# Reordering the expert-boundary work (combine, one-hot transpose, weight splits) across the PE, ACT and DVE streams of the MoE loop

A Trainium2 kernel in raw Bass, reviewed for correctness before it was run.

## The reference

~~~python
import jax, jax.numpy as jnp
from jax import lax
import numpy as np
D_MODEL = 1024
BATCH = 1
SEQ = 256
DEPTH = 2
N_MIXERS = 4
RMS_EPS = 1e-6
LN_EPS = 1e-5
MLA_HEADS = 16
MLA_Q_RANK = 384
MLA_KV_RANK = 256
MLA_NOPE = 64
MLA_ROPE = 32
MLA_V = 64
ROPE_BASE = 10000.0
Q_BLOCK = 128
LRU_WIDTH = D_MODEL
LRU_HEADS = 8
LRU_HEAD_DIM = LRU_WIDTH // LRU_HEADS
CONV_WIDTH = 4
LRU_C = 8.0
POOL_WINDOWS = (2, 4, 8, 16)
POOL_GROUP = D_MODEL // len(POOL_WINDOWS)
GMLP_WIDTH = D_MODEL
GMLP_GROUPS = 4
GMLP_GROUP_DIM = GMLP_WIDTH // GMLP_GROUPS
GMLP_CHUNK = 128
D_FF = 3584
N_EXPERTS = 8
TOP_K = 2
MOE_BLOCK = 256
kernel_name = "hybrid_interleaved_mla_rglru_pool_gmlp_moe"
def _count(m, period):
    return len(range(m, DEPTH, period))
def rmsnorm(x, g):
    xf = x.astype(jnp.float32)
    y = xf * lax.rsqrt(jnp.mean(xf * xf, axis=-1, keepdims=True) + RMS_EPS)
    return (y * g.astype(jnp.float32)).astype(x.dtype)
def layernorm(x, g, b):
    xf = x.astype(jnp.float32)
    mu = jnp.mean(xf, axis=-1, keepdims=True)
    var = jnp.mean(jnp.square(xf - mu), axis=-1, keepdims=True)
    y = (xf - mu) * lax.rsqrt(var + LN_EPS)
    return (y * g.astype(jnp.float32) + b.astype(jnp.float32)).astype(x.dtype)
def apply_rope(x, cos, sin):
    half = x.shape[-1] // 2
    x1 = x[..., :half].astype(jnp.float32)
    x2 = x[..., half:].astype(jnp.float32)
    return jnp.concatenate([x1 * cos - x2 * sin, x2 * cos + x1 * sin], axis=-1).astype(x.dtype)
def mla_mixer(h, positions, w_in, q_norm, kv_norm, w_uq, w_ukv, w_o):
    B, S, _ = h.shape
    lat = h @ w_in
    c_q, c_kv, k_rope = jnp.split(lat, [MLA_Q_RANK, MLA_Q_RANK + MLA_KV_RANK], axis=-1)
    c_q = rmsnorm(c_q, q_norm)
    c_kv = rmsnorm(c_kv, kv_norm)
    q = (c_q @ w_uq).reshape(B, S, MLA_HEADS, MLA_NOPE + MLA_ROPE)
    q_nope, q_rope = q[..., :MLA_NOPE], q[..., MLA_NOPE:]
    kv = (c_kv @ w_ukv).reshape(B, S, MLA_HEADS, MLA_NOPE + MLA_V)
    k_nope, v = kv[..., :MLA_NOPE], kv[..., MLA_NOPE:]
    half = MLA_ROPE // 2
    inv_freq = ROPE_BASE ** (-jnp.arange(half, dtype=jnp.float32) / half)
    ang = positions.astype(jnp.float32)[..., None] * inv_freq
    cos, sin = jnp.cos(ang), jnp.sin(ang)
    q_rope = apply_rope(q_rope, cos[:, :, None, :], sin[:, :, None, :])
    k_rope = apply_rope(k_rope, cos, sin)
    scale = (MLA_NOPE + MLA_ROPE) ** -0.5
    nb = S // Q_BLOCK
    qn = q_nope.reshape(B, nb, Q_BLOCK, MLA_HEADS, MLA_NOPE).transpose(1, 0, 2, 3, 4)
    qr = q_rope.reshape(B, nb, Q_BLOCK, MLA_HEADS, MLA_ROPE).transpose(1, 0, 2, 3, 4)
    key_pos = jnp.arange(S)
    def block(args):
        qn_b, qr_b, b_idx = args
        s = (jnp.einsum('bqhd,bkhd->bhqk', qn_b, k_nope)
             + jnp.einsum('bqhr,bkr->bhqk', qr_b, k_rope)).astype(jnp.float32) * scale
        q_pos = b_idx * Q_BLOCK + jnp.arange(Q_BLOCK)
        mask = key_pos[None, :] <= q_pos[:, None]
        s = jnp.where(mask, s, -jnp.inf)
        p = jax.nn.softmax(s, axis=-1).astype(v.dtype)
        return jnp.einsum('bhqk,bkhd->bqhd', p, v)
    o = lax.map(block, (qn, qr, jnp.arange(nb)))
    o = o.transpose(1, 0, 2, 3, 4).reshape(B, S, MLA_HEADS * MLA_V)
    return o @ w_o
def rglru_mixer(h, w_in, conv_w, conv_b, w_a, b_a, w_x, b_x, lam, w_out):
    B, S, _ = h.shape
    gate_br, x_br = jnp.split(h @ w_in, 2, axis=-1)
    gate_br = jax.nn.gelu(gate_br)
    xc = lax.conv_general_dilated(
        x_br, conv_w.reshape(CONV_WIDTH, 1, LRU_WIDTH).astype(x_br.dtype),
        window_strides=(1,), padding=[(CONV_WIDTH - 1, 0)],
        dimension_numbers=('NWC', 'WIO', 'NWC'), feature_group_count=LRU_WIDTH) + conv_b
    xh = xc.reshape(B, S, LRU_HEADS, LRU_HEAD_DIM)
    r = jax.nn.sigmoid((jnp.einsum('bshi,hij->bshj', xh, w_a).reshape(B, S, LRU_WIDTH) + b_a).astype(jnp.float32))
    i_g = jax.nn.sigmoid((jnp.einsum('bshi,hij->bshj', xh, w_x).reshape(B, S, LRU_WIDTH) + b_x).astype(jnp.float32))
    log_a = -LRU_C * r * jax.nn.softplus(-lam.astype(jnp.float32))
    a = jnp.exp(log_a)
    mult = jnp.sqrt(-jnp.expm1(2.0 * log_a))
    b = mult * (i_g * xc.astype(jnp.float32))
    def combine(left, right):
        a_l, b_l = left
        a_r, b_r = right
        return a_l * a_r, a_r * b_l + b_r
    _, hs = lax.associative_scan(combine, (a, b), axis=1)
    y = hs.astype(h.dtype) * gate_br
    return y @ w_out
def pool_mixer(h, w_grp, scale):
    B, S, D = h.shape
    hf = h.astype(jnp.float32)
    cs = jnp.pad(jnp.cumsum(hf, axis=1), ((0, 0), (1, 0), (0, 0)))
    t = jnp.arange(S)
    groups = []
    for g, w in enumerate(POOL_WINDOWS):
        c = cs[..., g * POOL_GROUP:(g + 1) * POOL_GROUP]
        upper = c[:, 1:]
        lower = jnp.pad(c[:, :S + 1 - w], ((0, 0), (w - 1, 0), (0, 0)))
        count = jnp.minimum(t + 1, w).astype(jnp.float32)[None, :, None]
        groups.append((upper - lower) / count - hf[..., g * POOL_GROUP:(g + 1) * POOL_GROUP])
    pooled = jnp.stack(groups, axis=2).astype(h.dtype)
    out = jnp.einsum('bsgc,gcd->bsgd', pooled, w_grp).reshape(B, S, D)
    return out * scale
def gmlp_mixer(h, w_in, ln_g, ln_b, w_s, b_s, w_out):
    B, S, _ = h.shape
    z = jax.nn.gelu(h @ w_in)
    u, v = jnp.split(z, 2, axis=-1)
    v = layernorm(v, ln_g, ln_b)
    nc = S // GMLP_CHUNK
    vg = v.reshape(B, nc, GMLP_CHUNK, GMLP_GROUPS, GMLP_GROUP_DIM)
    causal = jnp.tril(jnp.ones((GMLP_CHUNK, GMLP_CHUNK), dtype=bool))
    ws = jnp.where(causal[None], w_s, jnp.zeros_like(w_s))
    v2 = jnp.einsum('gts,bnsgc->bntgc', ws, vg) + b_s.T[:, :, None]
    v2 = v2.reshape(B, S, GMLP_WIDTH)
    return (u * v2) @ w_out
def swiglu(h, w_gate, w_up, w_down):
    return (jax.nn.silu(h @ w_gate) * (h @ w_up)) @ w_down
def moe_swiglu(h, w_router, w_gate, w_up, w_down):
    B, S, D = h.shape
    T = B * S
    A = T * TOP_K
    xt = h.reshape(T, D)
    logits = (xt @ w_router).astype(jnp.float32)
    top_val, top_idx = lax.top_k(logits, TOP_K)
    gates = jax.nn.softmax(top_val, axis=-1)
    exp_flat = top_idx.reshape(A)
    tok_flat = jnp.arange(A, dtype=jnp.int32) // TOP_K
    gate_flat = gates.reshape(A)
    order = jnp.argsort(exp_flat)
    exp_sorted = exp_flat[order]
    tok_sorted = tok_flat[order]
    gate_sorted = gate_flat[order]
    sizes = jnp.bincount(exp_flat, length=N_EXPERTS)
    starts = jnp.cumsum(sizes) - sizes
    padded = (sizes + MOE_BLOCK - 1) // MOE_BLOCK * MOE_BLOCK
    pad_end = jnp.cumsum(padded)
    pad_start = pad_end - padded
    dest = pad_start[exp_sorted] + (jnp.arange(A) - starts[exp_sorted])
    n_blocks = -(-(A + N_EXPERTS * (MOE_BLOCK - 1)) // MOE_BLOCK)
    P = n_blocks * MOE_BLOCK
    buf = jnp.zeros((P, D), h.dtype).at[dest].set(xt[tok_sorted])
    block_start = jnp.arange(n_blocks) * MOE_BLOCK
    block_expert = jnp.minimum(jnp.sum(pad_end[None, :] <= block_start[:, None], axis=1), N_EXPERTS - 1)
    def expert_block(args):
        xb, e = args
        return swiglu(xb, w_gate[e], w_up[e], w_down[e])
    out = lax.map(expert_block, (buf.reshape(n_blocks, MOE_BLOCK, D), block_expert)).reshape(P, D)
    contrib = out[dest] * gate_sorted[:, None].astype(out.dtype)
    y = jnp.zeros((T, D), h.dtype).at[tok_sorted].add(contrib)
    return y.reshape(B, S, D)
def setup_inputs(seed: int = 0) -> dict:
    key = jax.random.key(seed)
    ks = iter(jax.random.split(key, 40))
    def nrm(shape, fan_in):
        return jax.random.normal(next(ks), shape, jnp.float32) * fan_in ** -0.5
    def gain(shape):
        return 1.0 + 0.02 * jax.random.normal(next(ks), shape, jnp.float32)
    def bias(shape):
        return 0.02 * jax.random.normal(next(ks), shape, jnp.float32)
    n_mla, n_lru, n_pool, n_gmlp = (_count(m, N_MIXERS) for m in range(N_MIXERS))
    n_dense, n_moe = _count(0, 2), _count(1, 2)
    D = D_MODEL
    x = jax.random.normal(next(ks), (BATCH, SEQ, D), jnp.float32)
    positions = jnp.broadcast_to(jnp.arange(SEQ, dtype=jnp.int32)[None, :], (BATCH, SEQ))
    inp = {
        "x": x,
        "positions": positions,
        "norm_mix": gain((DEPTH, D)),
        "norm_ffn": gain((DEPTH, D)),
        "norm_final": gain((D,)),
        "mla_w_in": nrm((n_mla, D, MLA_Q_RANK + MLA_KV_RANK + MLA_ROPE), D),
        "mla_q_norm": gain((n_mla, MLA_Q_RANK)),
        "mla_kv_norm": gain((n_mla, MLA_KV_RANK)),
        "mla_w_uq": nrm((n_mla, MLA_Q_RANK, MLA_HEADS * (MLA_NOPE + MLA_ROPE)), MLA_Q_RANK),
        "mla_w_ukv": nrm((n_mla, MLA_KV_RANK, MLA_HEADS * (MLA_NOPE + MLA_V)), MLA_KV_RANK),
        "mla_w_o": nrm((n_mla, MLA_HEADS * MLA_V, D), MLA_HEADS * MLA_V),
        "lru_w_in": nrm((n_lru, D, 2 * LRU_WIDTH), D),
        "lru_conv_w": nrm((n_lru, CONV_WIDTH, LRU_WIDTH), CONV_WIDTH),
        "lru_conv_b": bias((n_lru, LRU_WIDTH)),
        "lru_w_a": nrm((n_lru, LRU_HEADS, LRU_HEAD_DIM, LRU_HEAD_DIM), LRU_HEAD_DIM),
        "lru_b_a": bias((n_lru, LRU_WIDTH)),
        "lru_w_x": nrm((n_lru, LRU_HEADS, LRU_HEAD_DIM, LRU_HEAD_DIM), LRU_HEAD_DIM),
        "lru_b_x": bias((n_lru, LRU_WIDTH)),
    }
    u = jax.random.uniform(next(ks), (n_lru, LRU_WIDTH), jnp.float32, 0.9, 0.999)
    a0 = u ** (1.0 / LRU_C)
    inp["lru_lam"] = jnp.log(a0) - jnp.log1p(-a0)
    inp.update({
        "lru_w_out": nrm((n_lru, LRU_WIDTH, D), LRU_WIDTH),
        "pool_w_grp": nrm((n_pool, len(POOL_WINDOWS), POOL_GROUP, POOL_GROUP), POOL_GROUP),
        "pool_scale": gain((n_pool, D)),
        "gmlp_w_in": nrm((n_gmlp, D, 2 * GMLP_WIDTH), D),
        "gmlp_ln_g": gain((n_gmlp, GMLP_WIDTH)),
        "gmlp_ln_b": bias((n_gmlp, GMLP_WIDTH)),
        "gmlp_w_s": nrm((n_gmlp, GMLP_GROUPS, GMLP_CHUNK, GMLP_CHUNK), GMLP_CHUNK),
        "gmlp_b_s": gain((n_gmlp, GMLP_GROUPS, GMLP_CHUNK)),
        "gmlp_w_out": nrm((n_gmlp, GMLP_WIDTH, D), GMLP_WIDTH),
        "ffn_w_gate": nrm((n_dense, D, D_FF), D),
        "ffn_w_up": nrm((n_dense, D, D_FF), D),
        "ffn_w_down": nrm((n_dense, D_FF, D), D_FF),
        "moe_w_router": nrm((n_moe, D, N_EXPERTS), D),
        "moe_w_gate": nrm((n_moe, N_EXPERTS, D, D_FF), D),
        "moe_w_up": nrm((n_moe, N_EXPERTS, D, D_FF), D),
        "moe_w_down": nrm((n_moe, N_EXPERTS, D_FF, D), D_FF),
    })
    return inp
def reference(x, positions, norm_mix, norm_ffn, norm_final,
              mla_w_in, mla_q_norm, mla_kv_norm, mla_w_uq, mla_w_ukv, mla_w_o,
              lru_w_in, lru_conv_w, lru_conv_b, lru_w_a, lru_b_a, lru_w_x, lru_b_x, lru_lam, lru_w_out,
              pool_w_grp, pool_scale,
              gmlp_w_in, gmlp_ln_g, gmlp_ln_b, gmlp_w_s, gmlp_b_s, gmlp_w_out,
              ffn_w_gate, ffn_w_up, ffn_w_down,
              moe_w_router, moe_w_gate, moe_w_up, moe_w_down):
    h = x
    for i in range(DEPTH):
        m, j = i % N_MIXERS, i // N_MIXERS
        hn = rmsnorm(h, norm_mix[i])
        if m == 0:
            mix = mla_mixer(hn, positions, mla_w_in[j], mla_q_norm[j], mla_kv_norm[j],
                            mla_w_uq[j], mla_w_ukv[j], mla_w_o[j])
        elif m == 1:
            mix = rglru_mixer(hn, lru_w_in[j], lru_conv_w[j], lru_conv_b[j], lru_w_a[j], lru_b_a[j],
                              lru_w_x[j], lru_b_x[j], lru_lam[j], lru_w_out[j])
        elif m == 2:
            mix = pool_mixer(hn, pool_w_grp[j], pool_scale[j])
        else:
            mix = gmlp_mixer(hn, gmlp_w_in[j], gmlp_ln_g[j], gmlp_ln_b[j], gmlp_w_s[j],
                             gmlp_b_s[j], gmlp_w_out[j])
        h = h + mix
        hn = rmsnorm(h, norm_ffn[i])
        k = i // 2
        if i % 2 == 0:
            h = h + swiglu(hn, ffn_w_gate[k], ffn_w_up[k], ffn_w_down[k])
        else:
            h = h + moe_swiglu(hn, moe_w_router[k], moe_w_gate[k], moe_w_up[k], moe_w_down[k])
    return rmsnorm(h, norm_final)
_drawn_inputs = setup_inputs
def setup_inputs(seed=0):
    import zlib
    import numpy as np
    out = dict(_drawn_inputs(seed))
    spreads = {}
    factors = {'norm_final': 8.962, 'mla_q_norm': 8.0, 'lru_b_a': 26.805, 'lru_b_x': 15.789}
    for name, (base, spread) in spreads.items():
        noise = np.random.default_rng([zlib.crc32(name.encode()), seed]).standard_normal(out[name].shape)
        drawn = base * np.exp(spread * noise) if base else spread * noise
        out[name] = __import__('jax').numpy.asarray(drawn.astype(out[name].dtype))
    for name, factor in factors.items():
        out[name] = (out[name] * factor).astype(out[name].dtype)
    return out
~~~

## The kernel before

This version passed the check below.

Parts that the change does not touch are left out, as marked.

~~~python
from contextlib import ExitStack
import numpy as np
import concourse.bass as bass
from concourse import mybir
F32 = mybir.dt.float32
F32R = mybir.dt.float32r
BF16 = mybir.dt.bfloat16
I32 = mybir.dt.int32
ALU = mybir.AluOpType
ACT = mybir.ActivationFunctionType
AX = mybir.AxisListType.X
P = 128
BANK = 512
BIG = 3.0e38
ROUND = 1.5 * 2.0 ** 23
RMS_EPS = 1e-6
def trunk(nc, x, positions, norm_mix, norm_ffn, norm_final, mla_w_in, mla_q_norm, mla_kv_norm,
          mla_w_uq, mla_w_ukv, mla_w_o, lru_w_in, lru_conv_w, lru_conv_b, lru_w_a, lru_b_a,
          lru_w_x, lru_b_x, lru_lam, lru_w_out, ffn_w_gate, ffn_w_up, ffn_w_down, moe_w_router,
          moe_w_gate, moe_w_up, moe_w_down, out):
    T, D = x.shape[1], x.shape[2]
    TT, KT = T // P, D // P
    QR, KVR = mla_q_norm.shape[1], mla_kv_norm.shape[1]
    LAT = mla_w_in.shape[2]
    ROPE = LAT - QR - KVR
    HALF = ROPE // 2
    HEADS, V = 16, 64
    NOPE = V
    QK = NOPE + ROPE
    SCALE = float(QK) ** -0.5
    F = ffn_w_gate.shape[2]
    E = moe_w_router.shape[2]
    STEPS = F // BANK
    SLOT_TOKENS = P
    SLOTS = 6
    UNIT = 2048
    CONV = lru_conv_w.shape[1]
    assert T == 256 and D == 1024 and F % BANK == 0 and LAT == 672
    with ExitStack() as ctx:
        def sb(stack, name, shape, dt):
            return stack.enter_context(nc.sbuf_tensor(name, shape, dt))
        def sem(name):
            return ctx.enter_context(nc.semaphore(name))
# ... lines 44 to 58 left out
        psum = ctx.enter_context(nc.psum_tensor("psum", [P, 8, BANK], F32))
# ... lines 60 to 131 left out
        Q_BANKS = [(4, 5, 6), (0, 1, 2)]
        KV_BANKS = [(3, 7, 4, 5), (6, 0, 1, 2)]
        decay = gain_lru.rearrange("p (c t) -> p c t", t=T)
        drive = x_br[:, :, CONV - 1:]
        CB, BA, LAM = 32, 40, 56
# ... lines 137 to 144 left out
        FFN_BASE = 2
        LRU_BASE = FFN_BASE + STEPS
        MOE_BASE = [LRU_BASE + (13 - s + SLOTS - 1) // SLOTS for s in range(SLOTS)]
# ... lines 148 to 243 left out
        xg_lo_s = sem("xg_lo_s")
        ohT_ps = sem("ohT_ps")
        ohT_ready = sem("ohT_ready")
        mg_ps = sem("mg_ps")
# ... lines 248 to 255 left out
        y_lo_s = sem("y_lo_s")
        comb_ps = sem("comb_ps")
        added = sem("added")
        out_ready = sem("out_ready")
# ... lines 260 to 264 left out
        W_IN, W_UQ, W_UKV, W_O = 0, 3, 6, 8
        UQ, UKV = mla_w_uq.shape[2], mla_w_ukv.shape[2]
        IN_TILES = [(0, 3), (3, 3), (6, 2)]
# ... lines 268 to 271 left out
        L_X, L_AX, L_G, L_OUT = 0, 4, 5, 9
# ... lines 273 to 282 left out
        def unit(t, s, b):
            return t[:, s, 0:UNIT // b * b].rearrange("p (a b) -> p a b", b=b)
        def load(sp, use, src):
            s, n = use
            if not isinstance(n, int) or n > 1:
                sp.wait_ge(lo_done[s], n - 1)
            a, b = src.shape[1], src.shape[2]
            dst = raw[:, s, 0:a * b].rearrange("p (a b) -> p a b", b=b)
            sp.dma_start(dst, src).then_inc(landed[s], 16)
        def split_hi(act, use, width=UNIT):
            s, n = use
            act.wait_ge(landed[s], n * 16)
            if not isinstance(n, int) or n > 1:
                act.wait_ge(used[s], n - 1)
            act.activation(w_hi[:, s, 0:width], raw[:, s, 0:width], ACT.Copy).then_inc(hi_done[s], 1)
        def split_lo(eng, use, width=UNIT):
            s, n = use
            eng.wait_ge(hi_done[s], n)
            eng.tensor_tensor(w_lo[:, s, 0:width], raw[:, s, 0:width], w_hi[:, s, 0:width].bitcast(F32),
                              ALU.subtract).then_inc(lo_done[s], 1)
        def ready(pe, use):
            s, n = use
            pe.wait_ge(lo_done[s], n)
        def product(pe, out_ap, terms, start=True, stop=True, marks=()):
            marks = dict(marks)
            for n, (sh, sl, mh, ml) in enumerate(terms):
                first, last = start and n == 0, stop and n == len(terms) - 1
                lone = dict(skip_group_check=True) if not (start and stop) else {}
                pe.matmul(out_ap, sh, mh, start=first, stop=False, **lone)
                pe.matmul(out_ap, sh, ml, start=False, stop=False, **lone)
# ... lines 313 to 497 left out
        def _(act):
            def copy(dst, src):
                return act.activation(dst, src, ACT.Copy)
            for n in range(W_IN, W_UQ):
                split_hi(act, mla_use(n), IN_TILES[n][1] * LAT)
            xT_high(act, 0, xTh_mla)
            for n in range(W_UQ, W_UKV):
                split_hi(act, mla_use(n), UQ)
            act.wait_ge(angles, 1)
            act.activation(trig[:], red[:], ACT.Sin).then_inc(trig_ready, 1)
# ... lines 508 to 514 left out
            for n in range(W_UKV, W_O):
                split_hi(act, mla_use(n), UKV)
            for t in range(TT):
                for b, n in enumerate([4, 1]):
# ... lines 519 to 529 left out
            for n in range(W_O, W_O + 2):
                split_hi(act, mla_use(n))
            for t in range(TT):
                for b in (0, 1):
# ... lines 534 to 538 left out
            for n in range(W_O + 2, W_O + 4):
                split_hi(act, mla_use(n))
            def qk_copy(h):
                act.wait_ge(qkT_ps, h + 1)
# ... lines 543 to 565 left out
            for s in (0, 1):
                split_hi(act, (s, FFN_BASE + 1))
            act.wait_ge(sp_in, 1)
            act.activation(sp_t[:, 0], sp_t[:, 1], ACT.Exp, scale=-1.0).then_inc(sp_exp, 1)
            xT_high(act, 1, xTh_ffn)
            for s in (2, 3):
                split_hi(act, (s, FFN_BASE + 1))
            with act.Fori(0, STEPS) as i:
                split_hi(act, (4, i + FFN_BASE + 1))
                act.wait_ge(fg_ps, i + 1)
                act.activation(hid_f[:, 0], psum[:, 0], ACT.Tanh, scale=0.5).then_inc(f_tanh, 1)
                split_hi(act, (5, i + FFN_BASE + 1))
                act.wait_ge(used[1], i + FFN_BASE + 1)
                act.activation(hid_f[:, 1], psum[:, 2], ACT.Tanh, scale=0.5).then_inc(f_tanh, 1)
                for t in range(TT):
                    act.wait_ge(fT_ps, i * TT + t + 1)
                    copy(hTh_f[:, t], psum[:, 2 * t].rearrange("p (a b) -> p a b", b=P)).then_inc(fT_hi, 1)
                    for s in (2 * t, 2 * t + 1):
                        split_hi(act, (s, i + FFN_BASE + 2))
            s_ax = lru_use(L_AX)
            act.wait_ge(wx_landed, 16)
            split_hi(act, s_ax)
            xT_high(act, 2, xTh_lru)
            split_hi(act, lru_use(L_G))
            def x_copy(c):
                s, n = lru_use(L_X + c // 2)
# ... lines 592 to 616 left out
            SPLITS = {2: L_G + 1, 4: L_G + 2, 6: L_G + 3, 8: L_OUT, 9: L_OUT + 1, 10: L_OUT + 2}
            for i in range(KT + 3):
                if i < KT:
                    x_copy(i)
                if 0 <= i - 1 < KT:
                    xc_high(i - 1)
                if 0 <= i - 3 < KT:
                    sigmoids(i - 3)
                if i in SPLITS:
                    split_hi(act, lru_use(SPLITS[i]))
            for h in range(2):
                s4 = slice(4 * h, 4 * h + 4)
                act.wait_ge(log_a, 4 * h + 4)
                act.activation(states[:, s4], decay[:, s4], ACT.Tanh, scale=-1.0).then_inc(a_ready, 1)
                act.activation(decay[:, s4], decay[:, s4], ACT.Exp).then_inc(a_ready, 1)
            for c in range(4):
                gate_out(c, ACT.Copy)
            for h in range(2):
                act.wait_ge(mult_in, 4 * h + 4)
                act.activation(states[:, 4 * h:4 * h + 4], states[:, 4 * h:4 * h + 4],
                               ACT.Sqrt).then_inc(mult_ready, 1)
            gate_out(4, ACT.Gelu_apprx_tanh)
            act.wait_ge(gate_copied, 4)
            act.activation(gate_br[:, 0:4], gate_br[:, 0:4], ACT.Gelu_apprx_tanh).then_inc(gelu_ready, 1)
            gate_out(5, ACT.Gelu_apprx_tanh)
            split_hi(act, lru_use(L_OUT + 3))
            gate_out(6, ACT.Gelu_apprx_tanh)
            gate_out(7, ACT.Gelu_apprx_tanh)
            act.wait_ge(y_ready, 1)
            copy(xTh_lru[:, 0:4, :], states[:, 0:4, :]).then_inc(yT_hi, 1)
            act.wait_ge(y_ready, 2)
            copy(xTh_lru[:, 4:8, :], states[:, 4:8, :]).then_inc(yT_hi, 1)
            for s in (1, 2):
                split_hi(act, (s, MOE_BASE[s] + 1))
            act.wait_ge(wr_in, 16)
            copy(wr_hi[:], wr[:]).then_inc(wr_hi_s, 1)
            split_hi(act, (0, MOE_BASE[0] + 1))
            xT_high(act, 3, xTh_moe)
            split_hi(act, (3, MOE_BASE[3] + 1))
            act.wait_ge(logit_ps, 1)
            copy(logits_T[:], psum[0:E, 4, 0:T]).then_inc(logit_copied, 1)
            for t in range(TT):
                copy(xn_hi[:, t], xn_moe[:, t]).then_inc(xnh_ready, 1)
            act.wait_ge(top_diff, 1)
            act.activation(rs[:, 3], rs[:, 2], ACT.Exp).then_inc(top_exp, 1)
            act.wait_ge(plan_ready, 1)
            n_pass = act.value_load(n_pass_i[0:1, 0:1], min_val=1, max_val=2)
            def xg_high(n):
                for b in range(2):
                    act.wait_ge(gather_ps, n * 2 + (b - 1))
                    copy(xg_hi[:, 4 * b:4 * b + 4, :],
                         psum[:, 6 + b].rearrange("p (a b) -> p a b", b=P)).then_inc(xg_hi_s, 1)
            def onehot_T_copy(n):
                act.wait_ge(ohT_ps, n)
                copy(onehot_T[:], psum[:, 1, 256:512].rearrange("p (a b) -> p a b", b=P)).then_inc(ohT_ready, 1)
            def use(s, step):
                return s, step + (MOE_BASE[s] + 1)
            def step_work(step, more=True, first=None, last=None):
                if first is not None:
                    act.wait_ge(used[5], use(5, step)[1] - 1)
                    for b in range(2):
                        copy(y_hi[:, b * BANK:(b + 1) * BANK], psum[:, 4 + b]).then_inc(y_hi_s, 1)
                split_hi(act, use(4, step))
                act.wait_ge(mg_ps, step + 1)
                act.activation(hid_m[:, 0:256], psum[:, 0, 0:256], ACT.Tanh, scale=0.5).then_inc(m_tanh, 1)
                split_hi(act, use(5, step))
                act.wait_ge(used[1], use(1, step)[1])
                act.activation(hid_m[:, 256:512], psum[:, 2, 0:256], ACT.Tanh, scale=0.5).then_inc(m_tanh, 1)
                for b in range(2):
                    if b == 1 and more:
                        for s in (0, 1):
                            split_hi(act, use(s, step + 1))
                    act.wait_ge(mT_ps, step * 2 + (b + 1))
                    copy(hTh_m[:, 2 * b:2 * b + 2],
                         psum[:, 2 * b, 256:512].rearrange("p (a b) -> p a b", b=P)).then_inc(mT_hi, 1)
                if first is not None:
                    onehot_T_copy(first + 2)
                if last is not None:
                    xg_high(last + 2)
                if more:
                    for s in (2, 3):
                        split_hi(act, use(s, step + 1))
            def expert_work(p, e, more):
                step, count = p * (E * STEPS) + e * STEPS, p * (E + 1) + e
                step_work(step, first=count)
                with act.Fori(1, STEPS - 1) as j:
                    step_work(step + j)
                step_work(step + (STEPS - 1), more=more, last=count)
            with act.Fori(0, n_pass) as p:
                xg_high(p * (E + 1) + 1)
                onehot_T_copy(p * (E + 1) + 1)
                with act.Fori(0, E - 1) as e:
                    expert_work(p, e, True)
                expert_work(p, E - 1, False)
                act.wait_ge(used[5], use(5, p * (E * STEPS))[1] + (E * STEPS - 1))
                for b in range(2):
                    copy(y_hi[:, b * BANK:(b + 1) * BANK], psum[:, 4 + b]).then_inc(y_hi_s, 1)
                with act.If(n_pass > p + 1):
                    for s in range(4):
                        split_hi(act, use(s, p * (E * STEPS) + E * STEPS))
        @block.tensor
        def _(pe):
            pe.wait_ge(const, 1)
            transpose_tokens(pe, 0, xn_mla)
            pe.wait_ge(xT_lo, 4)
            for t in range(TT):
                if t == 1:
                    pe.wait_ge(cols_ready, 1)
                    pe.transpose(psum[:, 0, 0:TT], pos_f, ident[0:TT, 0:TT]).then_inc(rows_ps, 1)
                    pe.transpose(psum[:, 1, 0:64], rows[0:64, :], ident[0:64, 0:64]).then_inc(rows_ps, 1)
                for b, (c0, c1) in enumerate([(0, BANK), (BANK, LAT)]):
                    terms, marks = [], {}
                    last = t == TT - 1 and b == 1
                    for n, (k0, nk) in enumerate(IN_TILES):
                        if t == 0 and b == 0:
                            ready(pe, mla_use(n))
                        s = mla_use(n)[0]
                        for a in range(nk):
                            tok = slice(t * P, (t + 1) * P)
                            terms.append((xTh_mla[:, k0 + a, tok], xTl_mla[:, k0 + a, tok],
                                          unit(w_hi, s, LAT)[:, a, c0:c1], unit(w_lo, s, LAT)[:, a, c0:c1]))
                        if last:
                            marks[len(terms) - 1] = used[s]
                    if not last:
                        marks[len(terms) - 1] = lat_ps
                    product(pe, psum[:, 4 + 2 * t + b, 0:c1 - c0], terms, marks=marks)
            pe.wait_ge(cols_ready, 3)
            for t in range(TT):
                pe.wait_ge(c_ready, t + 1)
                for b, n in enumerate([4, 1]):
                    for a in range(n):
                        col = (4 * b + a) * P
                        mm = pe.transpose(psum[:, 2 * t + b, a * P:(a + 1) * P],
                                          latent[:, t, col:col + P], ident[:])
                    mm.then_inc(c_ps, 1)
            def up_projection(first, tiles, k0, banks, done):
                for t in range(TT):
                    pe.wait_ge(c_lo_s, 2 * (t + 1))
                    for b, bank in enumerate(banks[t]):
                        terms, marks = [], {}
                        last = t == TT - 1 and b == len(banks[t]) - 1
                        for a in range(tiles):
                            s = mla_use(first + a)[0]
                            if t == 0 and b == 0:
                                ready(pe, mla_use(first + a))
                            tok = slice(t * P, (t + 1) * P)
                            cols = slice(b * BANK, (b + 1) * BANK)
                            terms.append((c_hi[:, k0 + a, tok], c_lo[:, k0 + a, tok], w_hi[:, s, cols], w_lo[:, s, cols]))
                            if last:
                                marks[a] = used[s]
                        if not last:
                            marks[tiles - 1] = done
                        for sm, n in BANK_FREE.get((first, t, b), ()):
                            pe.wait_ge(sm, n)
                        product(pe, psum[:, bank], terms, marks=marks)
            BANK_FREE = {
# ... lines 773 to 817 left out
            for i in range(HEADS + 4):
# ... lines 819 to 824 left out
                if i < HEADS:
                    transpose_qk(i)
            def out_projection(use, first, hT, lT, done, rest=None):
                for t in range(TT):
                    for b in range(2):
                        terms, marks = [], {}
                        last = t == TT - 1 and b == 1
                        for a in range(KT):
                            s = use(first + a // 2)[0]
                            if t == 0 and b == 0 and a % 2 == 0:
                                ready(pe, use(first + a // 2))
                            tok, cols = slice(t * P, (t + 1) * P), slice(b * BANK, (b + 1) * BANK)
                            terms.append((hT[:, a, tok], lT[:, a, tok], unit(w_hi, s, D)[:, a % 2, cols],
                                          unit(w_lo, s, D)[:, a % 2, cols]))
                            if last and a % 2 == 1:
                                marks[a] = used[s]
                        if not last:
                            marks[KT - 1] = done
                        if t == 0 and b == 0 and rest is not None:
                            product(pe, psum[:, 0], terms[0:4], stop=False)
                            pe.wait_ge(*rest)
# ... lines 846 to 923 left out
            pe.wait_ge(yT_lo, 1)
            pe.wait_ge(ri_ready, 2 * KT)
            out_projection(lru_use, L_OUT, xTh_lru, xTl_lru, out_ps, rest=(yT_lo, 2))
            transpose_tokens(pe, 3, xn_moe)
            pe.wait_ge(xT_lo, 16)
            pe.wait_ge(wr_lo_s, 1)
            product(pe, psum[0:E, 4, 0:T], [(wr_hi[:, a], wr_lo[:, a], xTh_moe[:, a], xTl_moe[:, a])
                                            for a in range(KT)], marks={KT - 1: logit_ps})
            pe.wait_ge(logit_copied, 1)
            for t in range(TT):
                mm = pe.transpose(psum[:, 5, t * E:(t + 1) * E], logits_T[:, t * P:(t + 1) * P], ident[0:E, 0:E])
            mm.then_inc(logit_ps, 1)
            pe.wait_ge(mask_ready, 1)
            pe.wait_ge(moe_const, 6)
            sel = rt[:, 6]
            pe.matmul(psum[:, 6, 0:E], before[:], sel[:, 0], start=True, stop=True)
            pe.matmul(psum[:, 6, E:2 * E], before[:], sel[:, 1], start=True, stop=False)
            pe.matmul(psum[:, 6, E:2 * E], ones[:], sel[:, 0], start=False, stop=True)
            pe.matmul(psum[:, 6, 2 * E:3 * E], ones[:], sel[:, 0], start=True, stop=False)
            pe.matmul(psum[:, 6, 2 * E:3 * E], ones[:], sel[:, 1], start=False, stop=True).then_inc(rank_ps, 1)
            pe.wait_ge(plan_ready, 1)
            n_pass = pe.value_load(n_pass_i[0:1, 0:1], min_val=1, max_val=2)
            pe.wait_ge(xn_lo_ready, TT)
            def gather(n):
                pe.wait_ge(onehot_ready, n * 2)
                for b in range(2):
                    for a in range(4):
                        kt = 4 * b + a
                        for t in range(TT):
                            cols = slice(kt * P, (kt + 1) * P)
                            o = psum[:, 6 + b, a * P:(a + 1) * P]
                            pe.matmul(o, xn_hi[:, t, cols], onehot[:, t], start=t == 0, stop=False)
                            mm = pe.matmul(o, xn_lo[:, t, cols], onehot[:, t], start=False, stop=t == TT - 1)
                    mm.then_inc(gather_ps, 1)
            def transpose_onehot():
                for t in range(TT):
                    mm = pe.transpose(psum[:, 1, 256 + t * P:256 + (t + 1) * P], onehot[:, t].bitcast(F32), ident[:])
                mm.then_inc(ohT_ps, 1)
            def use(s, step):
                return s, step + (MOE_BASE[s] + 1)
            def expert_step(step, first=None, last=None):
                def half_layer(w, f, bank, marks):
                    if f == 0:
                        for s in (2 * w, 2 * w + 1):
                            ready(pe, use(s, step))
                    cols = slice(f * 256, (f + 1) * 256)
                    product(pe, psum[:, bank, 0:256], [
                        (xg_hi[:, a], xg_lo[:, a], unit(w_hi, 2 * w + a // 4, BANK)[:, a % 4, cols],
                         unit(w_lo, 2 * w + a // 4, BANK)[:, a % 4, cols]) for a in range(KT)], marks=marks)
                def transpose_hidden(f):
                    pe.wait_ge(m_hid, step * 2 + (f + 1))
                    for a in range(2):
                        mm = pe.transpose(psum[:, 2 * f, 256 + a * P:256 + (a + 1) * P],
                                          hid_m[:, (2 * f + a) * P:(2 * f + a + 1) * P], ident[:])
                    mm.then_inc(mT_ps, 1)
                def down(f, b, marks):
                    product(pe, psum[:, 4 + b], [
                        (hTh_m[:, 2 * f + a], hTl_m[:, 2 * f + a],
                         unit(w_hi, 4 + f, D)[:, a, b * BANK:(b + 1) * BANK],
                         unit(w_lo, 4 + f, D)[:, a, b * BANK:(b + 1) * BANK]) for a in range(2)],
                        start=False, stop=False, marks=marks)
                half_layer(0, 0, 0, {KT - 1: mg_ps})
                half_layer(1, 0, 1, {KT - 1: mu_ps})
                if first is not None:
                    combine(first, 0)
                half_layer(0, 1, 2, {3: used[0], 7: used[1]})
                if first is not None:
                    combine(first, 1)
                transpose_hidden(0)
                if first is not None:
                    transpose_onehot()
                half_layer(1, 1, 3, {3: used[2], 7: used[3]})
                if first is not None:
                    for b in range(2):
                        pe.matmul(psum[:, 4 + b, 0:P], zeros[:], zeros[:], start=True, stop=False,
                                  skip_group_check=True)
                if last is not None:
                    pe.wait_ge(added, last * 4 + 5)
                    gather(last + 2)
                ready(pe, use(4, step))
                pe.wait_ge(mT_lo, step * 2 + 1)
                down(0, 0, {})
                transpose_hidden(1)
                down(0, 1, {1: used[4]})
                ready(pe, use(5, step))
                pe.wait_ge(mT_lo, step * 2 + 2)
                down(1, 0, {})
                down(1, 1, {1: used[5]})
            def combine(count, t):
                if t == 0:
                    pe.wait_ge(y_lo_s, count * 2 + 2)
                    pe.wait_ge(ohT_ready, count + 1)
                    pe.wait_ge(xg_lo_s, count * 2 + 2)
                else:
                    pe.wait_ge(added, count * 4 + 3)
                for b in range(2):
                    cols = slice(b * BANK, (b + 1) * BANK)
                    pe.matmul(psum[:, 6 + b], onehot_T[:, t], y_hi[:, cols], start=True, stop=False)
                    pe.matmul(psum[:, 6 + b], onehot_T[:, t], y_lo[:, cols], start=False,
                              stop=True).then_inc(comb_ps, 1)
            with pe.Fori(0, n_pass) as p:
                pe.wait_ge(added, p * (4 * (E + 1)) + 1)
                for b in range(2):
                    for a in range(4):
                        pe.matmul(psum[:, 4 + b, a * P:(a + 1) * P], zeros[:], zeros[:], start=True, stop=True)
                gather(p * (E + 1) + 1)
                transpose_onehot()
                with pe.Fori(0, E) as e:
                    count, step = p * (E + 1) + e, p * (E * STEPS) + e * STEPS
                    pe.wait_ge(xg_lo_s, count * 2 + 2)
                    pe.wait_ge(ohT_ready, count + 1)
                    expert_step(step, first=count)
                    with pe.Fori(1, STEPS - 1) as j:
                        expert_step(p * (E * STEPS) + e * STEPS + j)
                    expert_step(step + (STEPS - 1), last=count)
                for t in range(TT):
                    combine(p * (E + 1) + E, t)
        @block.vector
        def _(dve):
            links = [0]
            var_count = [0]
            def link(ins):
                links[0] += 1
                ins.then_inc(link_s, 1)
                dve.wait_ge(link_s, links[0])
                return ins
            def inverse_rms(n, src, scratch, width, at=0):
                for i in range(n):
                    link(dve.tensor_tensor_reduce(scratch[i], src[i], src[i], 1.0, 0.0, ALU.mult, ALU.add,
                                                  sumsq[:, at + i:at + i + 1]))
                s = slice(at, at + n)
                link(dve.tensor_scalar(rstd[:, s], sumsq[:, s], 1.0 / width, RMS_EPS, ALU.mult, ALU.add))
                dve.sem_inc(var_ready, 1)
                var_count[0] += 1
                dve.wait_ge(rstd_ready, var_count[0])
            def norm(t, xn, gain, arrived, done=xn_ready):
                inverse_rms(1, [res[:, t]], [xn[:, t]], D, at=t)
                dve.wait_ge(arrived, 16)
                dve.scalar_tensor_tensor(out=xn[:, t], in0=res[:, t], scalar=rstd[:, t:t + 1], in1=gain[:],
                                         op0=ALU.mult, op1=ALU.mult).then_inc(done, 1)
# ... lines 1064 to 1322 left out
            link(dve.tensor_scalar(rs[:, 4], rs[:, 3], 1.0, None, ALU.add))
            link(dve.reciprocal(rs[:, 4], rs[:, 4]))
            link(dve.tensor_tensor(rs[:, 5], rs[:, 3], rs[:, 4], ALU.mult))
            link(dve.tensor_tensor(rt[:, 5], rt[:, 2], spread(rs[:, 4]), ALU.mult))
            link(dve.tensor_tensor(rt[:, 7], rt[:, 4], spread(rs[:, 5]), ALU.mult))
            link(dve.memset(gates[:, :, 0:1], 0.0))
            link(dve.tensor_tensor(gates[:, :, 1:E + 1], rt[:, 5], rt[:, 7], ALU.add))
            dve.wait_ge(rank_ps, 1)
            ranks = psum[:, 6, 0:2 * E].rearrange("p (t e) -> p t e", e=E)
            link(dve.scalar_tensor_tensor(out=rt[:, 1], in0=ranks, scalar=1.0, in1=rt[:, 6], op0=ALU.add,
                                          op1=ALU.mult))
            link(dve.tensor_scalar(key[:, :, 0:E], rt[:, 1], -1.0, None, ALU.add))
            link(dve.tensor_reduce(rs[:, 6, 0:1], psum[:, 6, 2 * E:3 * E], AX, ALU.max))
            dve.tensor_scalar(n_pass_i[:], rs[0:1, 6, 0:1], float(SLOT_TOKENS), 1.0, ALU.is_gt,
                              ALU.add).then_inc(plan_ready, 1)
            dve.sem_inc(added, 1)
            dve.wait_ge(plan_ready, 1)
            n_pass = dve.value_load(n_pass_i[0:1, 0:1], min_val=1, max_val=2)
            def one_hot(e):
                for t in range(TT):
                    dve.tensor_scalar(onehot[:, t], slot_no[:], key[:, t, bass.ds(e, 1)], None,
                                      ALU.is_equal).then_inc(onehot_ready, 1)
            def xg_low(n):
                for b in range(2):
                    dve.wait_ge(xg_hi_s, n * 2 + (b - 1))
                    dve.tensor_tensor(xg_lo[:, 4 * b:4 * b + 4, :], psum[:, 6 + b].rearrange("p (a b) -> p a b", b=P),
                                      xg_hi[:, 4 * b:4 * b + 4, :].bitcast(F32), ALU.subtract).then_inc(xg_lo_s, 1)
            def use(s, step):
                return s, step + (MOE_BASE[s] + 1)
            def y_low(n):
                for b in range(2):
                    cols = slice(b * BANK, (b + 1) * BANK)
                    dve.wait_ge(y_hi_s, n * 2 + (b - 1))
                    dve.tensor_tensor(y_lo[:, cols], psum[:, 4 + b], y_hi[:, cols].bitcast(F32),
                                      ALU.subtract).then_inc(y_lo_s, 1)
            def add_results(count, e, t):
                for b in range(2):
                    dve.wait_ge(comb_ps, count * 4 + (2 * t + b + 1))
                    r = res[:, t, b * BANK:(b + 1) * BANK]
                    dve.scalar_tensor_tensor(out=r, in0=psum[:, 6 + b], scalar=gates[:, t, bass.ds(e, 1)],
                                             in1=r, op0=ALU.mult, op1=ALU.add).then_inc(added, 1)
            def step_work(step, more=True, first=None, last=None):
                def silu(f):
                    cols = slice(256 * f, 256 * (f + 1))
                    dve.wait_ge(m_tanh, step * 2 + (f + 1))
                    dve.scalar_tensor_tensor(out=hid_m[:, cols], in0=hid_m[:, cols], scalar=1.0,
                                             in1=psum[:, 2 * f, 0:256], op0=ALU.add, op1=ALU.mult).then_inc(m_mid, 1)
                def times_up(f):
                    cols = slice(256 * f, 256 * (f + 1))
                    dve.wait_ge(m_mid, step * 2 + (f + 1))
                    if f == 0:
                        dve.wait_ge(mu_ps, step + 1)
                    else:
                        dve.wait_ge(used[3], use(3, step)[1])
                    dve.scalar_tensor_tensor(out=hid_m[:, cols], in0=hid_m[:, cols], scalar=0.5,
                                             in1=psum[:, 2 * f + 1, 0:256], op0=ALU.mult,
                                             op1=ALU.mult).then_inc(m_hid, 1)
                def hT_low(f):
                    dve.wait_ge(mT_hi, step * 2 + (f + 1))
                    dve.tensor_tensor(hTl_m[:, 2 * f:2 * f + 2], psum[:, 2 * f, 256:512].rearrange("p (a b) -> p a b", b=P),
                                      hTh_m[:, 2 * f:2 * f + 2].bitcast(F32), ALU.subtract).then_inc(mT_lo, 1)
                if first is not None:
                    y_low(first[0] + 1)
                split_lo(dve, use(4, step))
                silu(0)
                times_up(0)
                if first is not None:
                    dve.wait_ge(added, first[0] * 4 + 1)
                    add_results(*first, 0)
                silu(1)
                hT_low(0)
                if first is not None:
                    add_results(*first, 1)
                times_up(1)
                if more:
                    split_lo(dve, use(0, step + 1))
                hT_low(1)
                if first is not None:
                    dve.wait_ge(ohT_ps, first[0] + 2)
                    one_hot(first[1] + 1)
                if last is not None:
                    xg_low(last[0] + 2)
                if more:
                    for s in (2, 3):
                        split_lo(dve, use(s, step + 1))
            def expert_work(p, e, more):
                step, count = p * (E * STEPS) + e * STEPS, p * (E + 1) + e
                step_work(step, first=(count, e))
                with dve.Fori(1, STEPS - 1) as j:
                    step_work(step + j)
                step_work(step + (STEPS - 1), more=more, last=(count, e))
            dve.sem_inc(pass_over, 1)
            with dve.Fori(0, n_pass) as p:
                dve.wait_ge(pass_over, p + 1)
                one_hot(0)
                xg_low(p * (E + 1) + 1)
                with dve.Fori(0, E - 1) as e:
                    expert_work(p, e, True)
                expert_work(p, E - 1, False)
                y_low(p * (E + 1) + (E + 1))
                dve.wait_ge(added, p * (4 * (E + 1)) + 4 * E + 1)
                for t in range(TT):
                    add_results(p * (E + 1) + E, E, t)
                dve.wait_ge(added, p * (4 * (E + 1)) + 4 * (E + 1) + 1)
                dve.tensor_scalar(key[:, :, 0:E], key[:, :, 0:E], float(-SLOT_TOKENS), None,
                                  ALU.add).then_inc(pass_over, 1)
                with dve.If(n_pass > p + 1):
                    for s in (0, 2, 3):
                        split_lo(dve, use(s, p * (E * STEPS) + E * STEPS))
            for t in range(TT):
                norm(t, xn_out, gain_out, gain_in[5], out_ready)
_INS = ["x", "positions", "norm_mix", "norm_ffn", "norm_final", "mla_w_in", "mla_q_norm", "mla_kv_norm",
        "mla_w_uq", "mla_w_ukv", "mla_w_o", "lru_w_in", "lru_conv_w", "lru_conv_b", "lru_w_a", "lru_b_a",
        "lru_w_x", "lru_b_x", "lru_lam", "lru_w_out", "ffn_w_gate", "ffn_w_up", "ffn_w_down", "moe_w_router",
        "moe_w_gate", "moe_w_up", "moe_w_down"]
def kernel(**inputs):
    import numpy as _np
    import concourse.bacc as _bacc
    from concourse import mybir as _mybir
    from concourse.bass_utils import run_bass_kernel_spmd as _run
    nc = _bacc.Bacc("TRN2", target_bir_lowering=False, num_devices=1)
    arrays, args = {}, []
    for name in _INS:
        a = _np.ascontiguousarray(inputs[name])
        arrays[f"in_{name}"] = a
        args.append(nc.dram_tensor(f"in_{name}", a.shape, _mybir.dt.from_np(a.dtype), kind="ExternalInput").ap())
    out = nc.dram_tensor("out", inputs["x"].shape, _mybir.dt.float32, kind="ExternalOutput").ap()
    trunk(nc, *args, out)
    r = _run(nc, [arrays], core_ids=[0])
    return r.results[0]["out"]
~~~

## The change

The first step of each expert also scatters the previous expert's result back to the tokens. That extra work sits in the middle of the SwiGLU critical path. The change moves the second half of the combine behind the last up-projection half, and moves its result additions, the one-hot refresh and the `onehot_T` copy to the end of the step. The high split of weight slot 2 is issued earlier, so the next step's weights are ready sooner. A new wait on `comb_ps` keeps the `onehot_T` copy behind the combine that still reads the old contents.

~~~diff
--- before.py
+++ after.py
@@ -683,20 +683,20 @@
                 act.wait_ge(used[1], use(1, step)[1])
                 act.activation(hid_m[:, 256:512], psum[:, 2, 0:256], ACT.Tanh, scale=0.5).then_inc(m_tanh, 1)
                 for b in range(2):
                     if b == 1 and more:
-                        for s in (0, 1):
+                        for s in (0, 1, 2):
                             split_hi(act, use(s, step + 1))
                     act.wait_ge(mT_ps, step * 2 + (b + 1))
                     copy(hTh_m[:, 2 * b:2 * b + 2],
                          psum[:, 2 * b, 256:512].rearrange("p (a b) -> p a b", b=P)).then_inc(mT_hi, 1)
-                if first is not None:
-                    onehot_T_copy(first + 2)
                 if last is not None:
                     xg_high(last + 2)
                 if more:
-                    for s in (2, 3):
-                        split_hi(act, use(s, step + 1))
+                    split_hi(act, use(3, step + 1))
+                if first is not None:
+                    act.wait_ge(comb_ps, first * 4 + 4)
+                    onehot_T_copy(first + 2)
             def expert_work(p, e, more):
                 step, count = p * (E * STEPS) + e * STEPS, p * (E + 1) + e
                 step_work(step, first=count)
                 with act.Fori(1, STEPS - 1) as j:
@@ -986,15 +986,14 @@
                 half_layer(1, 0, 1, {KT - 1: mu_ps})
                 if first is not None:
                     combine(first, 0)
                 half_layer(0, 1, 2, {3: used[0], 7: used[1]})
-                if first is not None:
-                    combine(first, 1)
                 transpose_hidden(0)
                 if first is not None:
                     transpose_onehot()
                 half_layer(1, 1, 3, {3: used[2], 7: used[3]})
                 if first is not None:
+                    combine(first, 1)
                     for b in range(2):
                         pe.matmul(psum[:, 4 + b, 0:P], zeros[:], zeros[:], start=True, stop=False,
                                   skip_group_check=True)
                 if last is not None:
@@ -1385,27 +1384,26 @@
                     y_low(first[0] + 1)
                 split_lo(dve, use(4, step))
                 silu(0)
                 times_up(0)
+                silu(1)
+                hT_low(0)
                 if first is not None:
                     dve.wait_ge(added, first[0] * 4 + 1)
                     add_results(*first, 0)
-                silu(1)
-                hT_low(0)
-                if first is not None:
-                    add_results(*first, 1)
                 times_up(1)
                 if more:
                     split_lo(dve, use(0, step + 1))
                 hT_low(1)
-                if first is not None:
-                    dve.wait_ge(ohT_ps, first[0] + 2)
-                    one_hot(first[1] + 1)
                 if last is not None:
                     xg_low(last[0] + 2)
                 if more:
                     for s in (2, 3):
                         split_lo(dve, use(s, step + 1))
+                if first is not None:
+                    add_results(*first, 1)
+                    dve.wait_ge(ohT_ps, first[0] + 2)
+                    one_hot(first[1] + 1)
             def expert_work(p, e, more):
                 step, count = p * (E * STEPS) + e * STEPS, p * (E + 1) + e
                 step_work(step, first=(count, e))
                 with dve.Fori(1, STEPS - 1) as j:
~~~

## The check

The check is the build for the chip, then a run in the instruction-level simulator with its race detector on. The run must end, and the outputs must be finite and agree with the reference within bounds. The ways it can end:

A. it passes
B. a data race: two accesses to the same memory (SBUF, PSUM or DRAM) that nothing orders, a PSUM bank conflict among them
C. a semaphore race: a wait that different increments can meet, or an increment or clear that is not ordered with a wait and can change what the wait sees
D. deadlock or hang: instructions wait on each other for ever, whether the build finds the cycle, the simulator stops, or the run times out
E. NaN or inf turns up in an output or on the way
F. wrong values: finite, but they differ from the reference by more than the check allows
G. a read of memory that was never written or still holds another tile's data, or an access out of bounds
H. the build refuses the kernel: no space, an operand or instruction that the hardware rules do not allow, or a check of the builder such as low-precision accumulation
I. the chip stops the program with an error

## The review, before the run

The sizes are `STEPS` = 7 and `E` = 8. Within an expert, step 0 has `first`, step 6 has `last`, and no step has both.

**Counts**
- `comb_ps` rises by 2 per `combine` call, so it reaches `count*4+4` after `combine(count, 1)`. ACT's new `act.wait_ge(comb_ps, first * 4 + 4)` is exactly that value, and PE is the only producer. The overwrite of `onehot_T` is ordered.
- `added` starts at 1. `combine(first, 1)` waits for `count*4+3`, which is reached by `add_results(first, 0)`. `gather` waits for `last*4+5`, which covers all four additions.
- `ohT_ps`, `ohT_ready` and `onehot_ready` keep their increments per expert.

**Deadlock**
- PE's `combine(first, 1)` needs DVE's `add_results(first, 0)`. That follows `silu(1)` and `hT_low(0)`, which need `half_layer(0, 1, 2)` and `transpose_hidden(0)`. PE issues both earlier.
- `times_up(1)` needs `used[3]` from `half_layer(1, 1, 3)`, which PE issues before the moved combine.
- ACT's early `split_hi` of slot 2 needs `used[2]` from that same half layer, and `landed[2]`. The load waits only for the previous `lo_done[2]`.
- ACT's `b == 1` copy needs `transpose_hidden(1)`, which follows the combine. No cycle results.

**Buffers found safe**
- Banks 6 and 7: `add_results(*first, 1)` now reads them late, but the next writer is `gather` in step 6, behind `added`.
- Banks 4 and 5: `combine(first, 0)` still waits for `y_lo_s` before the zeroing matmuls.
- `onehot`: `one_hot` still waits for `ohT_ps`, and `gather` for `onehot_ready`.
- `w_hi` slot 2: `used[2]` guards the earlier overwrite. `w_lo` slot 2 follows `hi_done[2]`.
- `hid_m`, `hTh_m` and `xg_hi` keep their orderings.
- Arithmetic, shapes and dtypes are unchanged.

**Least trusted place: PSUM bank 1**

`transpose_onehot` writes `psum[:, 1, 256 + t * P:...]`, and ACT's `onehot_T_copy` reads `psum[:, 1, 256:512]`. PE's next write to bank 1 is `half_layer(1, 0, 1, ...)` of step 1, in columns 0:256 with `start=True`.

Before the change, ACT ran the copy first and then `split_hi` of slots 2 and 3. PE's `ready` for those slots waits on `lo_done`, DVE's `split_lo` waits on `hi_done`, and ACT raised `hi_done` after the copy. That chain ordered the bank.

After the change, slot 2 is split before the `b == 1` copy, and `split_hi(act, use(3, step + 1))` also precedes `onehot_T_copy(first + 2)`. All four `hi_done` values that lead to step 1 rise before the copy. DVE's `split_lo` of slots 2 and 3 now also runs before its own tail work. PE can therefore pass `ready` and write bank 1 while ACT's copy is still pending.

PE waits for `ohT_ready` only at the next expert's start or at the pass's final combine. The new `comb_ps` wait orders PE before ACT, which is the other direction. No visible wait replaces the lost edge.

The columns are disjoint, but the Trainium skill's PSUM page says two engines on one bank and quadrant collide even at disjoint columns, and asks for guards by bank.

In time the copy would probably win. It covers 256 columns, while `split_lo` of slot 3 covers 2048 fp32 elements and must finish before PE starts. A detector that looks only at overlapping bytes or at simulated time could stay silent. One that judges unordered accesses by bank reports PE against ACT in the first expert. The values would very likely stay right.

A 0.27, B 0.66, C 0.02, D 0.02, E 0.00, F 0.01, G 0.01, H 0.01, I 0.00

Forecast: B

## The result

The version failed with a data race.

~~~text
PsumBankConflict: PSUM bank conflict (core 0): PE WRITE(psum) and the earlier Activation READ(psum) both use PSUM bank 1, partitions 0-31, and nothing orders them: the earlier instruction is Activation instruction #281 and engine PE is only synchronized with Activation instructions through #280. Two engines may not access one 2048-byte PSUM bank within the same 32-partition quadrant at the same time, reads included and whether or not their bytes overlap (here partitions 0-127 on Activation and 0-127 on PE): the bank is one single-ported RAM per partition and the hardware does not arbitrate. On trn2 the NEFF runs to completion and NRT reports TRAINIUM_NC_ERROR_TYPE_PSUM_COLLISION (NRT_EXEC_COMPLETED_WITH_ERR, code 1004), a colliding read can return corrupted data and a colliding Activation or DVE write is mostly dropped; measured for every pairing of a PE write, an Activation read or write and a DVE read or write in one block, clean across quadrants and across banks. Order the two with a semaphore wait, or put them on different banks. (neuron-cc's scheduler fences such pairs, in a pass concourse does not run; Tile serializes the accesses to each PSUM bank.)
Prior Instruction I-1048 : ACT Activation wait:S[ohT_ps]>=R[Activation_tmp_1045] out=[dt.float32r@onehot_T_set:[[256, 128], [1, 256]]] in=[dt.float32@psum_set+768:[[4096, 128], [1, 256]], 0, 1, 0] func=ActivationFunctionType.Copy  update:S[ohT_ready]++1
Current Instruction I-3126 :  PE Matmult wait:S[lo_done3]>=R[PE_tmp_3097] out=[dt.float32@psum_set+512:[[4096, 128], [1, 256]]] in=[dt.float32r@w_hi_set+4096:[[12288, 128], [1, 256]], dt.float32r@xTh_moe_set:[[2048, 128], [1, 128]]] start_tensor_calc=True stop_tensor_calc=False tile_size=(128, 128) tile_position=(0, 0) 
~~~

## The repair

A later version passed the same check. Against the failing version:

~~~diff
--- before.py
+++ after.py
@@ -685,23 +685,23 @@
                 for b in range(2):
                     if b == 1 and more:
                         for s in (0, 1, 2):
                             split_hi(act, use(s, step + 1))
                     act.wait_ge(mT_ps, step * 2 + (b + 1))
                     copy(hTh_m[:, 2 * b:2 * b + 2],
                          psum[:, 2 * b, 256:512].rearrange("p (a b) -> p a b", b=P)).then_inc(mT_hi, 1)
                 if last is not None:
                     xg_high(last + 2)
-                if more:
-                    split_hi(act, use(3, step + 1))
                 if first is not None:
                     act.wait_ge(comb_ps, first * 4 + 4)
                     onehot_T_copy(first + 2)
+                if more:
+                    split_hi(act, use(3, step + 1))
             def expert_work(p, e, more):
                 step, count = p * (E * STEPS) + e * STEPS, p * (E + 1) + e
                 step_work(step, first=count)
                 with act.Fori(1, STEPS - 1) as j:
                     step_work(step + j)
                 step_work(step + (STEPS - 1), more=more, last=count)
             with act.Fori(0, n_pass) as p:
                 xg_high(p * (E + 1) + 1)
                 onehot_T_copy(p * (E + 1) + 1)
~~~

## Which parts matter

Each of these was run through the same check:

- only the part of the repair at lines 694 to 695 (from `if more:`) of the failing version: deadlocked ("DeadlockException: Deadlock detected! / simulate(): machine quiescent with 43 timeline(s) still parked — deadlock: /   core 0 I-1070: parked on SemWait { wait: SyncWait { sync_type: semaphore, id: 119, ant_name: Some("used1"), wait_mode: sem_ge_reg, wait_value: None, wait_reg: Some("Activation_tmp_1053") }, receive_overhead_ns: 8 }")
- only the part of the repair at lines 699 to 699 (from `def expert_work(p, e, more):`) of the failing version: failed with a data race ("RaceCondition: Single-core race (core 0) / WRITE(w_hi) without proper synchronization with prior op WRITE(w_hi) which is Activation instruction #280, but this WRITE is only synchronized with Activation instructions through #275. / Prior Instruction I-1037 : ACT Activation wait:S[used3]>=R[Activation_tmp_992] out=[dt.float32r@w_hi_set+6144:[[12288, 128], [1, 2048]]] in=[dt.float32@raw_set+6144:[[12288, 128], [1, 2048]], 0, 1, 0] func=ActivationFunctionType.Copy  update:S[hi_done3]++1")

## Why

The fault is an ordering edge that the change removed from ACT's stream in `step_work`. Two uses of PSUM bank 1 are left unordered.

- ACT's `onehot_T_copy(first + 2)` reads `psum[:, 1, 256:512]`. The message shows this as `psum_set+768`, which is 512 for bank 1 plus column 256.
- PE's `half_layer(1, 0, 1, {KT - 1: mu_ps})` writes columns 0 to 255 of the same bank, at `psum_set+512`. Its first matmul takes `w_hi_set+4096`, which is slot 2 at 2048 per slot, and waits on `lo_done3`.

In an expert's step 0, the bank 1 write of that step precedes `transpose_onehot()` on PE, and the copy waits on `ohT_ps`. The next write to bank 1 after the copy is therefore `half_layer(1, 0, 1, ...)` of step 1.

Nothing in step 1 waits on `ohT_ready`. PE takes that wait at the head of an expert and in `combine` with `t == 0`. The only order between the copy and the write was indirect. ACT raises `hi_done` in `split_hi`, DVE's `split_lo` waits on it and raises `lo_done`, and PE's `ready` waits on that.

Before the change ACT ran the copy and then split slots 2 and 3, so the chain carried the copy along. After it, slots 0, 1 and 2 are split inside the `b` loop and `split_hi(act, use(3, step + 1))` stands ahead of the copy. Every split that PE waits for in step 1 ahead of its bank 1 write then precedes the copy.

The numbers in the message agree. PE is synchronized with ACT through #280, and the copy is #281. The second partial run names #280 as the write of `w_hi_set+6144`, slot 3, which updates `hi_done3`. The code up to that instruction is the same in both versions, so PE's knowledge stopped one instruction short of the copy.

The new `act.wait_ge(comb_ps, first * 4 + 4)` does not help. It makes ACT follow PE's combine, which protects `onehot_T`. It does not make PE follow ACT.

The repair moves `split_hi(act, use(3, step + 1))` below the copy. The chain through `hi_done3` and `lo_done3` then starts after the copy again. This is a cure by order and not a silenced check, because PE cannot pass `ready` for slot 3 until an ACT instruction behind the copy has finished. Slot 2 may stay early, since one late slot is enough.

The two partial runs are the halves of this one move, and each breaks something else.

- With only the deletion, no split of slot 3 for step 1 exists. On PE, `half_layer(1, 0, 1)` waits for slot 3 and stands ahead of `half_layer(0, 1, 2)`, which raises `used[1]`. ACT's tanh of that later step waits on `used1`, as the report shows. The parked places of PE and DVE follow from the code and are not printed.
- With only the insertion, slot 3 is split twice. The second write of `w_hi` races with the first, so that run stops on a fault of its own and says nothing about bank 1.

The whole repair passing is what decides. It leaves in place the moved `combine(first, 1)`, DVE's new order, the early split of slot 2 and the `comb_ps` wait, so none of these needs to be undone. An explicit PE wait on `ohT_ready` before step 1's write would also give the order (not run). The evidence does not settle whether the two accesses overlapped in simulated time.

## On a chip

The hazard is real: the Trainium skill's PSUM page says a PE write and a ScalarE read in one bank and quadrant at the same moment raise `PSUM_COLLISION` and can corrupt the read, even at disjoint columns, which here would damage `onehot_T`. Whether they would meet is not shown. In the code the short copy stands right behind the slot 3 split, while PE must also wait for DVE's 2048-column `split_lo`, so an overlap looks unlikely.

## The review in hindsight

The review forecast B and named the right bank, the right two instructions and the right lost edge. The deciding step was to ask what had ordered the bank before the change: "ACT raised `hi_done` after the copy. That chain ordered the bank." It then checked that "All four `hi_done` values that lead to step 1 rise before the copy", and that the new `comb_ps` wait points the other way. The message's "through #280" against #281 confirms this.

One detail carries no weight for the order. The remark that DVE's `split_lo` "now also runs before its own tail work" is set among the causes, but DVE's tail never ordered ACT's copy, and the repair leaves DVE as it was. The 0.27 on A came from doubt whether the detector judges unordered accesses by bank, or looks only at overlapping bytes or at simulated time. By its message it judges by bank and quadrant, whether or not the bytes overlap, and asks what orders the two.

## What to carry to other kernels

When an instruction moves later in its engine's stream, list every semaphore increment it has moved behind, and ask which other engines relied on those increments to know that it had finished. An edge may be carried by a semaphore that belongs to a different buffer, as a weight split's `hi_done` here ordered a PSUM bank. Check PSUM by bank and quadrant, because disjoint columns do not separate two engines. A new wait that protects one direction does not protect the other.
